# A change to a kernel

A Trainium2 kernel in raw Bass. Each change is traced through the code before it is run; then its result is given, and at the end why.

## The inputs

From the reference program:

~~~python
D_MODEL = 1024
BATCH = 1
SEQ = 512
DEPTH = 2
HEAD_DIM = 64
H_A = 8
KV_RANK = 128
H_IDX = 8
D_IDX = 64
TOPK_MAX = 256
H_B = 8
Q_BLOCK = 128
N_BUCKETS = 32
T5_MAX_DIST = 128
G_C = 8
CHUNK = 128
C_WIDTH = G_C * HEAD_DIM
G_D = 8
D_WIDTH = G_D * HEAD_DIM
CONV_W = 3
D_FF = 2816
N_EVEN = (DEPTH + 1) // 2
N_ODD = DEPTH // 2
ALPHA = (2.0 * DEPTH) ** 0.25
BETA = (8.0 * DEPTH) ** -0.25
LN_EPS = 1e-5
EVEN_WIDTHS = (H_A * HEAD_DIM, KV_RANK, H_IDX * D_IDX, D_IDX, H_IDX,
               H_B * HEAD_DIM, H_B * HEAD_DIM, H_B * HEAD_DIM, H_B)
ODD_WIDTHS = (C_WIDTH, C_WIDTH, D_WIDTH, D_WIDTH, D_WIDTH)
EVEN_PROJ = sum(EVEN_WIDTHS)
ODD_PROJ = sum(ODD_WIDTHS)
EVEN_MIX = H_A * HEAD_DIM + H_B * HEAD_DIM
ODD_MIX = C_WIDTH + D_WIDTH
DEPTH_2 = 1
CTX_LEN = 256
GRID_W = 64
ATT_HEADS = 8
ATT_KV_HEADS = 2
ATT_GROUP = ATT_HEADS // ATT_KV_HEADS
ATT_HEAD_DIM = 64
ATT_WIDTH = ATT_HEADS * ATT_HEAD_DIM
ATT_KV_WIDTH = ATT_KV_HEADS * ATT_HEAD_DIM
ROPE_THETA = 10000.0
def setup_inputs(seed=0):
    out = dict(first_inputs(seed))
    for name, value in second_inputs(seed + 1).items():
        if name != "x":
            out[name + "_2"] = value
    return out
def setup_inputs(seed=0):
    import zlib
    import numpy as np
    out = dict(_drawn_inputs(seed))
    spreads = {}
    factors = {'rel_bias': 3.224,
     'od_sgu_g': 8.0,
     'od_sgu_b': 3.558,
     'ctx_2': 6.271,
     'c_ctx_2': 2.825,
     'b_mod_2': 2.71,
     'g_norm1_2': 8.0,
     'g_q_2': 8.0,
     'g_k_2': 8.0,
     'lb_raw_2': 8.0,
     'g_hg_2': 8.0,
     'g_norm2_2': 8.0,
     'g_final_2': 2.732}
    for name, (base, spread) in spreads.items():
        noise = np.random.default_rng([zlib.crc32(name.encode()), seed]).standard_normal(out[name].shape)
        drawn = base * np.exp(spread * noise) if base else spread * noise
        out[name] = __import__('jax').numpy.asarray(drawn.astype(out[name].dtype))
    for name, factor in factors.items():
        out[name] = (out[name] * factor).astype(out[name].dtype)
    return out
~~~

## The kernel

This version passes the check below. Parts that the changes do not touch are left out, as marked.

~~~python
import math
from contextlib import ExitStack
import concourse.bass as bass
import numpy as np
from concourse import mybir
F32 = mybir.dt.float32
F32R = mybir.dt.float32r
U8 = mybir.dt.uint8
ALU = mybir.AluOpType
ACT = mybir.ActivationFunctionType
AX = mybir.AxisListType
P = 128
D = 1024
KD = D // P
# ... lines 15 to 17 left out
HEADS, HD = 8, 64
D_IDX = 64
# ... lines 20 to 39 left out
RAW, SPLIT = 4, 2
CHUNK = 11 * P
class Weights:
    def __init__(self, signals, dram, kt, before):
        self.dram, self.n, self.kt, self.cols = dram, dram.shape[0], kt, kt * P
        self.before, self.next, self.order = before, None, None
        self.loaded, self.high, self.low, self.used = signals
        self.c0 = before.c0 + before.n if before else 0
        self.l0 = [before.l0[s] + len(range(s, before.n, RAW)) if before else 0 for s in range(RAW)]
        self.freed = [before.c0 + max(range(s, before.n, SPLIT)) + 1 if before else 0 for s in range(SPLIT)]
# ... lines 50 to 56 left out
def build(nc, A, out):
    with ExitStack() as ctx:
# ... lines 59 to 81 left out
        mean_of = keep("mean_of", [P, P])
# ... lines 83 to 88 left out
        bank = [psum[:, b * T:(b + 1) * T] for b in range(8)]
        signals = ([sem(f"w_loaded{s}") for s in range(RAW)], sem("w_high"), sem("w_low"), sem("w_used"))
        W, before = {}, None
        for name, kt in (("ev_in", KD), ("ev_out", KD), ("up0", KD), ("down0", NFF // 2),
                         ("od_in", KD), ("od_out", KD), ("up1", KD), ("down1", NFF // 2),
                         ("sb_in", KD), ("sb_out", KD), ("up2", KD), ("down2", NFF // 2)):
            W[name] = Weights(signals, A[name], kt, before)
            if before:
                before.next = W[name]
            before = W[name]
# ... lines 99 to 101 left out
        def prefetch(sp, w):
            for s in range(RAW):
                if w.before:
                    sp.wait_ge(w.low, w.before.c0 + max(range(s, w.before.n, RAW)) + 1)
# ... lines 106 to 115 left out
        def split_high(act, w, i, j):
# ... lines 117 to 120 left out
            elif w.before:
# ... lines 122 to 163 left out
        class Stage(Part):
# ... lines 165 to 224 left out
            def high(self, act, i, j, ahead):
                if ahead:
                    split_high(act, self.w, i, j + SPLIT)
                elif self.follow:
                    split_high(act, self.follow.w, 0, i * RAW + j + SPLIT - self.w.n)
            def low(self, dve, i, j, ahead):
                if ahead:
                    split_low(dve, self.w, i, j + SPLIT)
                elif self.follow:
# ... lines 234 to 248 left out
        at = ARENA
        hT, at = sb("ev_hT", [P, EV_N, T], at=at)
        near, at = sb("near_bias", [P, HEADS, 2 * P], at=at)
        far, at = sb("far_bias", [P, HEADS], at=at)
        w_uk, at = sb("w_uk", [P, 4, P], at=at)
        w_uv, at = sb("w_uv", [P, HEADS, HD], at=at)
        c_tm, at = sb("c_tm", [P, NB, P], at=at)
        v_tm, at = sb("v_tm", [P, NB, HEADS * HD], at=at)
        wtm, at = sb("wtm", [P, NB, HEADS], at=at)
        fq8, at = sb("fq8", [P, NB, HEADS], at=at)
        cumf, at = sb("cumf", [HEADS, T], at=at)
        causal, at = sb("causal", [P, P], at=at)
        ncum8, at = sb("ncum8", [P, HEADS, T], at=at)
        top8, at = sb("top8", [P, 8], at=at)
# ... lines 263 to 266 left out
        pTa, at = sb("pTa", [P, NB, 4, P], at=at)
        pTb, at = sb("pTb", [P, 2, NB, P], at=at)
        Xa_at = at
        Xa, at = sb("addend", [P, 3, T], at=at)
# ... lines 271 to 336 left out
        with nc.Block() as block:
# ... lines 338 to 365 left out
            def _(pool):
# ... lines 367 to 377 left out
                for u, (kind, i, h) in enumerate(units):
# ... lines 379 to 388 left out
                    else:
                        if h == 0 and i:
                            pool.wait_ge(a["mneg"], i)
                        elif h == 0:
# ... lines 393 to 402 left out
            def _(act):
# ... lines 404 to 413 left out
                act.dma_start(mean_of[:, :], A["mean_of"]).then_inc(s_par, 16)
# ... lines 415 to 417 left out
                def log_gates(part):
                    f = hT[0:HEADS, EV_MISC, :]
                    cf = A["place"]["b_f"]
                    if part == 0:
                        act.wait_ge(s_par, 48)
                        act.wait_ge(acc_free[0], ev.f0[0] + 2)
                        nc.scalar.activation(lf[:, 0, :], f, ACT.Abs, bias=cols[0:HEADS, cf:cf + 1]).then_inc(a["lsig"], 1)
                    elif part == 1:
                        act.wait_ge(a["lsig"], 1)
                        nc.scalar.activation(lf[:, 1, :], lf[:, 0, :], ACT.Exp, scale=-1.0).then_inc(a["lsig"], 1)
                    else:
                        act.wait_ge(a["lsig"], 2)
                        nc.scalar.activation(lf[:, 2, :], lf[:, 1, :], ACT.Ln, bias=1.0).then_inc(a["lsig"], 1)
                def relu(n):
# ... lines 432 to 436 left out
                    nc.scalar.activation(rbuf[:, n % 2, 0:n_w], bank[2 + n % 3][:, 0:n_w], ACT.Relu,
                                         scale=float(D_IDX) ** -0.5).then_inc(a["relu"], 1)
# ... lines 439 to 442 left out
                for c in range(GROUP_FROM):
# ... lines 444 to 461 left out
                    for h in spreads(c):
                        act.wait_ge(a["spread"], h + 1)
                        nc.scalar.activation(ncum8[:, h, :], bank[5][:, :], ACT.Copy, scale=-8.0).then_inc(a["spread_out"], 1)
# ... lines 465 to 467 left out
                def queries_out(i, half):
                    act.wait_ge(a["index"], row_queries(i, half))
                    nc.scalar.activation(qlT[:, i % 2, 4 * half:4 * half + 4, :], bank[6][:, :].rearrange("p (h q) -> p h q", h=4),
                                         ACT.Copy, scale=float(HD) ** -0.5).then_inc(a["relu"], 1)
# ... lines 472 to 487 left out
                def step(s):
                    if s < len(units):
# ... lines 490 to 492 left out
                        nc.scalar.activation(t, t, ACT.Exp, bias=stat[:, 0, s:s + 1], scale=-1.0,
# ... lines 494 to 532 left out
            def _(dve):
# ... lines 534 to 600 left out
                def step(s):
# ... lines 602 to 605 left out
                    if s < len(units):
# ... lines 607 to 612 left out
                        nc.vector.tensor_tensor_reduce(
                            out=tl[:, s % RING, 0:n], in0=logits_bank(s)[:, 0:n], in1=Xa[:, s % 3, 0:n],
                            scale=-1.0 if kind == "a" else -float(HD) ** -0.5, scalar=3.0e38, op0=ALU.add, op1=ALU.min,
# ... lines 616 to 622 left out
                    if s in o_b_low:
                        m, src, count = o_b_low[s]
                        dve.wait_ge(a["o_b_hi"], count)
# ... lines 626 to 650 left out
            def _(pe):
                w = W["ev_in"]
                def index(n):
# ... lines 654 to 656 left out
                    elif n == 0:
# ... lines 658 to 803 left out
        hidH, at = sb("hidH", [P, NFF, T], F32R, at=HID)
        hidL, at = sb("hidL", [P, NFF, T], F32R, at=at)
        scratch = at - 9 * T * 4
        sq, at_s = sb("sq", [P, 2, T], at=scratch)
        rstd, at_s = sb("rstd", [P, T], at=at_s)
        yt, at_s = sb("y", [P, 3, T], at=at_s)
        ht, at_s = sb("h", [P, 3, T], at=at_s)
        zsum, at = sb("zsum", [P, T], at=at)
        ab, at = sb("gate_value", [P, 2, T], at=at)
        hid, at = sb("hid", [P, T], at=at)
# ... lines 814 to 816 left out
        csil, at = sb("c_silu", [P, D], at=MOD)
        cctx, at = sb("cctx_silu", [P, D], at=at)
        mod_raw, at = sb("mod_raw", [P, 2, D], at=at)
        mod_part, at = sb("mod_part", [P, RAW, 2], at=at)
        mod_product = psum[:, 2 * T:2 * T + D]
        mod_in = [sem(f"mod_in{s}") for s in range(2)]
        c_in, c_silu, mod_used, mod_kept, mod_evac = map(sem, ("c_in", "c_silu", "mod_used", "mod_kept", "mod_evac"))
        mod_tiles = modT[:, :, :].rearrange("p (i j) v -> p i j v", j=RAW)
        class Modulation:
            rest, both = mod_n - mod_ctx, mod_ctx
            loops = (mod_n - mod_ctx) // RAW
            def load(self, pool, s, c):
                pool.dma_start(mod_raw[:, s, :], A["mod"][c]).then_inc(mod_in[s], 16)
            def silu(self, act):
                act.wait_ge(c_in, 32)
                nc.scalar.activation(csil[:, :], csil[:, :], ACT.Silu).then_inc(c_silu, 1)
                nc.scalar.activation(cctx[:, :], cctx[:, :], ACT.Silu).then_inc(c_silu, 1)
            def load_rest(self, pool):
                pool.dma_start(csil[:, :], A["c_rows"][0]).then_inc(c_in, 16)
                pool.dma_start(cctx[:, :], A["c_rows"][1]).then_inc(c_in, 16)
                for n in range(2):
                    self.load(pool, n, mod_ctx + n)
                for n in range(2, RAW):
                    pool.wait_ge(mod_used, n - 1)
                    self.load(pool, n % 2, mod_ctx + n)
                with pool.Fori(1, self.loops) as i:
                    for j in range(RAW):
                        pool.wait_ge(mod_used, i * RAW + (j - 1))
                        self.load(pool, j % 2, i * RAW + (mod_ctx + j))
            def load_both(self, pool):
                for n in range(2):
                    pool.wait_ge(mod_used, self.rest - 1 + n)
                    self.load(pool, n, n)
                for n in range(2, self.both):
                    pool.wait_ge(mod_used, self.rest + 2 * (n - 1))
                    self.load(pool, n % 2, n)
            def row_sums(self, s, silu, column):
                return nc.vector.tensor_tensor_reduce(out=mod_product, in0=mod_raw[:, s, :], in1=silu[:, :], scale=1.0, scalar=0.0,
                                                      op0=ALU.mult, op1=ALU.add, accum_out=column)
            def sum_rest(self, dve, i, j):
                dve.wait_ge(mod_in[j % 2], i * 32 + (16 * (j // 2) - 16))
                if j == 0:
                    dve.wait_ge(mod_kept, i)
                if j:
                    dve.wait_ge(mod_used, i * RAW + (j - RAW))
                self.row_sums(j % 2, csil, mod_part[:, j, 0:1]).then_inc(mod_used, 1)
                if j == RAW - 1:
                    dve.wait_ge(mod_used, i * RAW)
                    nc.vector.tensor_copy(mod_tiles[:, i + (mod_ctx // RAW - 1), :, 0], mod_part[:, :, 0]).then_inc(mod_kept, 1)
            def sum_both(self, dve, i, j):
                dve.wait_ge(mod_in[j % 2], i * 32 + (16 * (j // 2) + 8 * self.rest + 16))
                if j == 0:
                    dve.wait_ge(mod_kept, i + (self.loops + 1))
                dve.wait_ge(mod_used, i * (2 * RAW) + (self.rest + 2 * j))
                self.row_sums(j % 2, cctx, mod_part[:, j, 1:2]).then_inc(mod_used, 1)
                dve.wait_ge(mod_used, i * (2 * RAW) + (self.rest + 2 * j + 1))
                self.row_sums(j % 2, csil, mod_part[:, j, 0:1]).then_inc(mod_used, 1)
                if j == RAW - 1:
                    dve.wait_ge(mod_used, i * (2 * RAW) + (self.rest + 2 * RAW))
                    nc.vector.tensor_copy(mod_tiles[:, i, :, :], mod_part[:, :, :]).then_inc(mod_kept, 1)
            def finish(self, dve):
                bm = A["place"]["b_mod"]
                dve.wait_ge(mod_kept, self.loops + self.both // RAW + 1)
                for v, n in enumerate((mod_n, mod_ctx)):
                    nc.vector.tensor_tensor(modT[:, 0:n, v], modT[:, 0:n, v], cols[:, bm:bm + n], ALU.add).then_inc(mod_evac, 1)
                dve.wait_ge(mod_evac, 2)
                for n, (scale, v, g) in enumerate(((8, 0, "g1"), (32, 0, "g2"), (8, 1, "g1"))):
                    g0 = A["place"][g]
                    nc.vector.scalar_tensor_tensor(gmod[:, n, :], modT[:, scale:scale + KD, v], 1.0, cols[:, g0:g0 + KD],
                                                   ALU.add, ALU.mult).then_inc(mod_evac, 1)
        s_zsum = sem("z_summed")
        s_out = sem("stored")
        nm = {n: sem("norm_" + n) for n in ("off", "sq", "zsq", "mean", "mean_sq", "var", "xc", "sum", "rstd", "y", "affine", "high")}
        count = dict.fromkeys([*nm, "zsum", "tap", "conv", "silu", "hid", "hid_hi", "hid_lo", "warm"], 0)
        ff = {n: sem("ffn_" + n) for n in ("tap", "conv", "silu", "hid", "hid_hi", "hid_lo")}
        def load_table(function):
            n, e = take("warm", 1), A["place"]["eps"]
            nc.scalar.activation(warm[:, n:n + 1], cols[:, e:e + 1], function)
        def take(name, n):
            count[name] += n
            return count[name] - n
        zsq, tile_sq = hid, ab
        class Residual(Stage):
            def __init__(self, w, right, per, gate=None, hidden=None, x_base=None, mods=None):
                super().__init__(w, right, per, x_base)
                self.gate, self.hidden, self.mods = gate, hidden, mods
# ... lines 903 to 909 stand in the diff
            def written(self, eng, t):
                i, r = t
                nt = RAW // self.per
                if self.gate is None:
                    eng.wait_ge(nm["off"], i * nt + (self.c["off"] + r + 1))
                eng.wait_ge(acc_free[r % 2], i * (nt // 2) + (self.f0[r % 2] + r // 2 + 2))
            def last_written(self, eng):
                self.written(eng, (self.w.n // RAW, -1))
            def after_tiles(self, eng, body):
                for j in range(RAW):
                    body(0, j, RAW > j and j + SPLIT < self.w.n)
                chunks(eng, self.w.n, body, RAW)
            def gpsimd(self, pool):
                if self.mods:
                    self.mods.load_both(pool)
            def after_chunk(self, pe, j):
                if j == 2 and self.gate is None:
                    pe.wait_ge(acc_free[0], self.f0[0] + 2)
                    nc.tensor.matmul(bank[6][:, :], mean_of[:, :], xT[:, 0, :], start=True, stop=True).then_inc(nm["mean"], 1)
            def tensor(self, pe):
                if self.x_base is not None:
                    self.first_chunks(pe)
                else:
                    for j in range(RAW):
                        self.chunk(pe, 0, j)
                        self.after_chunk(pe, j)
                tiles(pe, self.w.n, lambda i, j: self.chunk(pe, i, j), RAW)
            def square(self, act, i, r):
                nt = RAW // self.per
                self.written(act, (i, r))
                if not (isinstance(i, int) and i * nt + r < 2):
                    act.wait_ge(nm["zsq"], i * nt + (self.c["zsq"] + r))
                nc.scalar.activation(tile_sq[:, r % 2, :], xT[:, i * nt + r, :], ACT.Square).then_inc(nm["sq"], 1)
            def scalar(self, act):
                self.first_high(act)
                def chunk(i, j, ahead):
                    t = j // self.per
                    if isinstance(i, int) and i * RAW + j == self.w.n - 1:
                        load_table(ACT.Ln)
                        self.square(act, i, t)
                        return
                    self.high(act, i, j, ahead)
                    if j % self.per == self.per - 1:
                        if not isinstance(i, int) or i or t >= self.begun:
                            self.square(act, i, t)
                        elif t == self.begun - 1:
                            for n in range(self.begun):
                                self.square(act, 0, n)
                self.after_tiles(act, chunk)
            def vector(self, dve):
                self.first_low(dve)
                if self.hidden is not None:
                    dve.wait_ge(ff["hid_lo"], self.hidden)
                if self.gate is None:
                    nc.vector.memset(zsum[:, :], 0.0).then_inc(s_zsum, 1)
                nc.vector.memset(zsq[:, :], 0.0).then_inc(nm["zsq"], 1)
                nt = RAW // self.per
                def take_off(i, r, scale):
                    dve.wait_ge(nm["mean"], self.c["mean"] + 1)
                    x = xT[:, i * nt + r, :]
                    nc.vector.scalar_tensor_tensor(x, bank[6][:, :], scale, x, ALU.mult, ALU.add).then_inc(nm["off"], 1)
                def add_tile(i, r):
                    self.written(dve, (i, r))
                    dve.wait_ge(s_zsum, i * nt + (self.c["zsum"] + r + 1))
                    nc.vector.tensor_tensor(zsum[:, :], zsum[:, :], xT[:, i * nt + r, :], ALU.add).then_inc(s_zsum, 1)
                def add_square(i, r):
                    dve.wait_ge(nm["sq"], i * nt + (self.c["sq"] + r + 1))
                    dve.wait_ge(nm["zsq"], i * nt + (self.c["zsq"] + r + 1))
                    nc.vector.tensor_tensor(zsq[:, :], zsq[:, :], tile_sq[:, r % 2, :], ALU.add).then_inc(nm["zsq"], 1)
                def chunk(i, j, ahead):
                    b, r = self.bank_of(j), j // self.per
                    first = isinstance(i, int) and i * nt + r < self.begun
                    if self.mods:
                        self.mods.sum_both(dve, i, j)
                    if j % self.per < self.per - 1:
                        self.low(dve, i, j, ahead)
                        return
                    x = xT[:, i * nt + r, :]
                    if not first:
                        add_square(i, r - 1)
                        if self.gate is None:
                            take_off(i, r, -KD / ALPHA)
                            dve.wait_ge(nm["off"], i * nt + (self.c["off"] + r + 1))
                    self.finished(dve, i, j)
                    if self.gate is None:
                        ins = nc.vector.scalar_tensor_tensor(x, x, ALPHA, bank[b][:, :], ALU.mult, ALU.add)
                    else:
                        ins = nc.vector.scalar_tensor_tensor(x, bank[b][:, :], modT[:, i * nt + (self.gate + r), 0:1], x,
                                                             ALU.mult, ALU.add)
                    self.emptied(ins, j)
                    if isinstance(i, int) and i * RAW + j == self.w.n - 1:
                        return
                    self.low(dve, i, j, ahead)
                    if first and r == self.begun - 1:
                        for n in range(self.begun):
                            if self.gate is None:
                                dve.wait_ge(acc_free[n % 2], self.f0[n % 2] + n // 2 + 2)
                                take_off(0, n, -float(KD))
                        for n in range(self.begun):
                            if self.gate is None:
                                add_tile(0, n)
                            if n:
                                add_square(0, n - 1)
# ... lines 1013 to 1018 stand in the diff
                self.low(dve, 0, self.w.n - 1, False)
        def keep_clock(pe, number):
            for _ in range(number):
                nc.tensor.matmul(bank[5][:, 0:P], mean_of[:, :], ident[:, :], start=True, stop=True)
        class Norm(Part):
            def __init__(self, kind, x, gain, shift, eps, right=None, ready=None, n=T, source=None, before=None):
                self.kind, self.x, self.gain, self.shift, self.eps, self.n = kind, x, gain, shift, eps, n
                self.right, self.source, self.before = right, source, before
                ln = kind == "ln"
                self.c = {m: take(m, k) for m, k in (
# ... lines 1029 to 1035 stand in the diff
            def summed(self):
                return self.at("sum", KD - 1 if self.source else 0)
            def full_there(self, eng, t):
                if t % 2 == 0:
                    eng.wait_ge(nm["affine"], self.at("affine", t // 2))
                else:
                    eng.wait_ge(nm["high"], self.at("high", t if self.right else t // 2))
            def full_of(self, t):
                return self.x[:, t, :] if self.kind == "ln" else ht[:, t % 3, 0:self.n]
            def tensor(self, pe):
                if self.c["rstd"]:
                    pe.wait_ge(nm["rstd"], self.c["rstd"])
                if self.kind == "ln":
                    pe.wait_ge(s_zsum, self.zsum)
                    pe.wait_ge(nm["off"], self.before.c["off"] + KD)
                    nc.tensor.matmul(bank[6][:, :], mean_of[:, :], zsum[:, :], start=True, stop=False)
                    self.before.last_written(pe)
                    nc.tensor.matmul(bank[6][:, :], mean_of[:, :], self.x[:, KD - 1, :], start=False, stop=True).then_inc(nm["mean"], 1)
                if self.c["var"] and not self.source:
# ... lines 1055 to 1067 stand in the diff
                                     start=t == 0, stop=t == KD - 1).then_inc(nm["sum"], 1)
            def scalar(self, act):
# ... lines 1070 to 1081 stand in the diff
                    nc.scalar.activation(r, bank[6][:, :], ACT.Square).then_inc(nm["mean_sq"], 1)
                    self.before.last_high(act)
                    act.wait_ge(nm["var"], self.at("var", 0))
                    var = r
                else:
                    if self.before:
                        self.before.last_high(act)
                    act.wait_ge(nm["sum"], self.summed())
                    var = bank[7][:, 0:self.n]
                nc.scalar.activation(r, var, ACT.Ln, bias=cols[:, e:e + 1]).then_inc(nm["rstd"], 1)
                act.wait_ge(nm["rstd"], self.at("rstd", 0))
                nc.scalar.activation(r, r, ACT.Exp, scale=-0.5).then_inc(nm["rstd"], 1)
                if self.right:
                    for t in range(KD):
                        act.wait_ge(nm["y"], self.at("y", t))
                        if t % 2:
                            self.full(act, t)
                        nc.scalar.activation(self.right[0][:, t, :], yt[:, t % 3, 0:self.n], ACT.Identity, bias=self.shift(t),
                                             scale=self.gain(t)).then_inc(nm["high"], 1)
            def full(self, act, t):
                act.wait_ge(nm["y"], self.at("y", t))
                if self.kind == "rms" and t >= 3:
                    act.wait_ge(self.ready[0], self.ready[1] + t - 2)
                ins = nc.scalar.activation(self.full_of(t), yt[:, t % 3, 0:self.n], ACT.Identity, bias=self.shift(t), scale=self.gain(t))
                if not self.right:
                    ins.then_inc(nm["high"], 1)
            def centre(self, dve, t):
                if self.kind == "ln" and t < KD:
                    nc.vector.tensor_tensor(self.x[:, t, :], self.x[:, t, :], bank[6][:, :], ALU.subtract).then_inc(nm["xc"], 1)
            def vector(self, dve):
                if self.kind == "ln":
                    dve.wait_ge(nm["mean_sq"], self.at("mean_sq", 0))
                    self.centre(dve, 0)
                    dve.wait_ge(nm["sum"], self.summed())
                    nc.vector.tensor_tensor(rstd[:, :], bank[7][:, :], rstd[:, :], ALU.subtract).then_inc(nm["var"], 1)
                if self.before:
                    self.before.last_low(dve)
# ... lines 1119 to 1130 stand in the diff
                            continue
                        if self.kind == "ln":
                            dve.wait_ge(nm["xc"], self.at("xc", t))
                        nc.vector.tensor_tensor(yt[:, t % 3, 0:self.n], self.x[:, t, :], rstd[:, 0:self.n], ALU.mult)\
                            .then_inc(nm["y"], 1)
                    if t and self.right:
                        v = t - 1
                        self.full_there(dve, v)
                        dve.wait_ge(nm["high"], self.at("high", v))
                        nc.vector.tensor_tensor(self.right[1][:, v, :], self.full_of(v), self.right[0][:, v, :].bitcast(F32),
                                                ALU.subtract).then_inc(self.ready[0], 1)
                    if t >= 2:
                        self.centre(dve, t + 2)
            def gpsimd(self, pool):
                if self.kind == "final":
                    return
                for t in range(0, KD, 2):
                    pool.wait_ge(nm["y"], self.at("y", t))
                    if self.kind == "rms" and t >= 3:
                        pool.wait_ge(self.ready[0], self.ready[1] + t - 2)
                    nc.gpsimd.tensor_scalar(self.full_of(t), yt[:, t % 3, 0:self.n], self.gain(t), self.shift(t), ALU.mult, ALU.add)\
                        .then_inc(nm["affine"], 1)
        class Up(Stage):
            def __init__(self, w, x_base, taps=None, mods=None):
                super().__init__(w, X, 1, x_base)
                self.taps, self.mods = taps, mods
                conv = taps is not None
                self.c = {n: take(n, m) for n, m in (("tap", 2 * NFF * conv), ("conv", 2 * NFF * conv), ("silu", NFF * conv),
                                                     ("hid", NFF * conv), ("hid_hi", NFF), ("hid_lo", NFF))}
                self.done = self.c["hid_lo"] + NFF
            def pair(self, name, i, j):
                return i * 2 + (self.c[name] + j // 2 + 1)
            def tap(self, i, j, n):
                return col[:, i * (3 * RAW) + (self.taps + 3 * j + n), :]
            def scalar(self, act):
                load_table(ACT.Silu)
                self.first_high(act)
                def tile(i, j, ahead):
                    gate, value = ab[:, 0, :], ab[:, 1, :]
                    if self.taps is None:
                        if j % 2 == 0:
                            self.finished(act, i, j)
                            self.emptied(nc.scalar.activation(gate, bank[0][:, :], ACT.Silu), j)
                    else:
                        if j % 2:
                            act.wait_ge(acc_free[0], self.free_at(i, j - 1) + 1)
                            nc.scalar.activation(gate, gate, ACT.Silu).then_inc(ff["silu"], 1)
                        self.finished(act, i, j)
                        nc.scalar.activation(value if j % 2 else gate, bank[j % 2][:, :], ACT.Copy,
                                             scale=self.tap(i, j, 2)).then_inc(ff["tap"], 1)
                    self.high(act, i, j, ahead)
                    if j % 2:
                        if self.taps is None:
                            act.wait_ge(acc_free[1], self.free_at(i, j) + 1)
                        else:
                            act.wait_ge(ff["hid"], self.pair("hid", i, j))
                        nc.scalar.activation(hidH[:, i * 2 + j // 2, :], hid[:, :], ACT.Copy).then_inc(ff["hid_hi"], 1)
                if self.mods:
                    for j in range(RAW):
                        tile(0, j, True)
                    self.mods.silu(act)
                chunks(act, self.w.n, tile, RAW if self.mods else 0)
            def gpsimd(self, pool):
                if self.mods:
                    self.mods.load_rest(pool)
            def vector(self, dve):
                self.first_low(dve)
                def tile(i, j, ahead):
                    b = j % 2
                    if self.taps is not None:
                        acc, y = bank[b], ab[:, b, :]
                        dve.wait_ge(ff["tap"], i * RAW + (self.c["tap"] + j + 1))
                        nc.vector.scalar_tensor_tensor(y[:, 1:T], acc[:, 0:T - 1], self.tap(i, j, 1), y[:, 1:T],
                                                       ALU.mult, ALU.add).then_inc(ff["conv"], 1)
                        dve.wait_ge(ff["conv"], i * RAW + (self.c["conv"] + j + 1))
                        self.emptied(nc.vector.scalar_tensor_tensor(y[:, 2:T], acc[:, 0:T - 2], self.tap(i, j, 0), y[:, 2:T],
                                                                    ALU.mult, ALU.add), j)
                    if b:
                        if self.taps is None:
                            dve.wait_ge(acc_free[0], self.free_at(i, j - 1) + 1)
                            self.finished(dve, i, j)
                            dve.wait_ge(ff["hid_lo"], self.pair("hid_lo", i, j) - 1)
                            self.emptied(nc.vector.tensor_tensor(hid[:, :], ab[:, 0, :], bank[1][:, :], ALU.mult), j)
                        else:
                            dve.wait_ge(ff["silu"], self.pair("silu", i, j))
                            dve.wait_ge(acc_free[1], self.free_at(i, j) + 1)
# ... lines 1217 to 1276 left out
        csq, at = sb("ctx_square", [P, 2, LC], at=place_c)
        czsq, at = sb("ctx_square_sum", [P, LC], at=at)
        crstd, at = sb("ctx_rstd", [P, LC], at=at)
        cy, at = sb("ctx_y", [P, 2, LC], at=at)
        cfull, at = sb("ctx_full", [P, 2, LC], at=at)
        assert at <= MOD
        cx = {n: sem("ctx_" + n) for n in ("sq", "zsq", "mean", "rstd", "y", "high", "full")}
        class Context:
# ... lines 1285 to 1287 left out
            def square(self, act, t):
                act.wait_ge(s_ctx, 16)
                if t >= 2:
                    act.wait_ge(cx["zsq"], t - 1)
                nc.scalar.activation(csq[:, t % 2, :], cT[:, t, :], ACT.Square).then_inc(cx["sq"], 1)
            def add_square(self, dve, t):
                dve.wait_ge(cx["sq"], t + 1)
                if t == 0:
                    nc.vector.tensor_copy(czsq[:, :], csq[:, 0, :]).then_inc(cx["zsq"], 1)
                else:
                    dve.wait_ge(cx["zsq"], t)
                    nc.vector.tensor_tensor(czsq[:, :], czsq[:, :], csq[:, t % 2, :], ALU.add).then_inc(cx["zsq"], 1)
            def mean(self, pe):
                pe.wait_ge(cx["zsq"], KD)
                nc.tensor.matmul(bank[7][:, 0:LC], mean_of[:, :], czsq[:, :], start=True, stop=True).then_inc(cx["mean"], 1)
            def rstd_log(self, act):
                e = A["place"]["eps"] + 1
                act.wait_ge(cx["mean"], 1)
                nc.scalar.activation(crstd[:, :], bank[7][:, 0:LC], ACT.Ln, bias=cols[:, e:e + 1]).then_inc(cx["rstd"], 1)
            def rstd_exp(self, act):
                act.wait_ge(cx["rstd"], 1)
                nc.scalar.activation(crstd[:, :], crstd[:, :], ACT.Exp, scale=-0.5).then_inc(cx["rstd"], 1)
# ... lines 1310 to 1316 left out
            def high(self, act, t):
# ... lines 1318 to 1320 left out
                nc.scalar.activation(cH[:, t, :], cy[:, t % 2, :], ACT.Identity, bias=modT[:, t, 1:2], scale=gmod[:, 2, t:t + 1])\
# ... lines 1322 to 1335 left out
        od_hT, at = sb("od_hT", [P, OD_N, T], at=ARENA)
        sgu_w, at = sb("sgu_w", [P, HEADS, P], at=at)
        sgu_b, at = sb("sgu_b", [P, 4, P], at=at)
        sgu_g, at = sb("sgu_g", [P, HEADS * HD], at=at)
        vtm, at = sb("v_gated", [P, NB, HEADS * HD], at=at)
        mixb, _ = sb("mixed", [P, 4, T], at=at)
        vsq, at = sb("v_square", [P, NB, HEADS * HD], at=at)
        vst, at = sb("v_stat", [P, 3, NB * HEADS], at=at)
# ... lines 1344 to 1349 left out
        class OddMixer(Project):
# ... lines 1351 to 1400 left out
            def scalar(self, act):
                self.first_high(act)
                k, e = A["place"]["od_conv"], A["place"]["eps"]
                def tap(m):
                    act.wait_ge(o["gz"], m + 1)
                    nc.scalar.activation(od_hT[:, OD_GC + m, :], od_hT[:, OD_Z + m, :], ACT.Copy,
                                         scale=col[:, k + 3 * m + 2, :]).then_inc(o["tap"], 1)
# ... lines 1408 to 1413 left out
                for c in range(OD_N - 1):
# ... lines 1415 to 1417 left out
                    if c == 7:
                        act.wait_ge(o["own"], 7)
                        nc.scalar.activation(vsq[:, :, :], vtm[:, :, :], ACT.Square).then_inc(o["square"], 1)
# ... lines 1421 to 1425 left out
                    if c == 9:
                        act.wait_ge(o["own"], 8)
                        nc.scalar.activation(vst[:, 2, :], vst[:, 1, :], ACT.Ln, bias=cols[:, e:e + 1], scale=1.0 / HD)\
# ... lines 1429 to 1431 left out
                        nc.scalar.activation(vst[:, 2, :], vst[:, 2, :], ACT.Exp, scale=-0.5).then_inc(o["rstd"], 1)
# ... lines 1433 to 1446 left out
            def vector(self, dve):
# ... lines 1448 to 1507 left out
                for c in range(OD_N):
# ... lines 1509 to 1514 left out
                    if 2 <= c < 6:
                        ctx_norm.add_square(dve, 2 * c - 4)
                        ctx_norm.add_square(dve, 2 * c - 3)
# ... lines 1518 to 1529 left out
        def layer(l, out_name, x_base=None, mods=None):
            n = [Residual(W[out_name], X, 1, x_base=x_base)]
            n.append(Norm("ln", xT, param(f"ln_g{l}0"), param(f"ln_b{l}0"), 0, X, (x_ready, take("x_ready", KD)), before=n[0]))
# ... lines 1533 to 1535 left out
        count["x_ready"] = KD
        stages = layer(0, "ev_out", mods=mods)
        stages[0].primed = True
        stages.append(Norm("ln", xT, param("ln_g01"), param("ln_b01"), 0, X, (x_ready, take("x_ready", KD)), before=stages[-1]))
        stages.append(OddMixer(W["od_in"], stages[-1].ready[1]))
        stages += layer(1, "od_out", x_base=stages[-1].x0)
        stages.append(Norm("ln", xT, param("ln_g11"), param("ln_b11"), 0, before=stages[-1]))
        stages.append(Norm("rms", xT, lambda t: gmod[:, 0, t:t + 1], lambda t: modT[:, t, 0:1], 1, X,
                           (x_ready, take("x_ready", KD)), source=stages[-1]))
# ... lines 1545 to 1577 left out
        sb_hT, at = sb("sb_hT", [P, SB_TILES, T], at=ARENA)
        sb_hc, at = sb("sb_hc", [P, CTX_TILES, LC], at=at)
        REGION = at
        kx, at = sb("gla_k", [P, 4, T], at=at)
        mixed, at = sb("gla_mixed", [P, 3, T], at=at)
        ksum, at = sb("gla_key_sum", [P, T], at=at)
        kds, at = sb("gla_keys_decayed", [P, 5 * P], at=at)
        kd_tm, at = sb("gla_kd_tm", [P, 5, P], at=at)
        inside, at = sb("gla_inside", [P, T], at=at)
        LATE = at
        eb, at = sb("gla_since", [P, 3, T], at=at)
        state, at = sb("gla_state", [P, 2, NB, P], at=at)
        aT, at = sb("gla_weights", [P, 2, NB, P], at=at)
        v_tm7, at = sb("gla_v_tm", [P, 2, NB + 2, P], at=at)
        turn64, at = sb("rope_turn", [P, P], at=at)
        mean64, at = sb("mean_of_head", [P, P], at=at)
# ... lines 1594 to 1600 left out
        lbs, at = sb("gla_lb", [P, 6, U7], at=split_at + 3 * CHUNK * 4 + SLACK)
        gain_hg, at = sb("gla_gain", [P, 1], at=at)
        assert at <= split_end
        rope, at = sb("rope", [P, 4, T], at=CTX_AT)
        nrot, at = sb("head_rot", [P, 2, T], at=at)
        nsin, at = sb("head_sin", [P, 2, T], at=at)
        qst, at = [], CTX_AT
# ... lines 1608 to 1612 left out
        kall, at = sb("keys", [P, NK], at=REGION + 2 * T * 4)
        kst, at = sb("keys_split", [P, 2, 2, NK], F32R, at=at)
        vall, at = sb("values", [P, KT, P], at=at)
        st2, at = sb("stat2", [P, 3, 32], at=at)
        assert at <= LATE
        pT2, at = sb("probs_t", [P, KT, 4, P], at=LATE)
        pr2, at = sb("probs2", [P, 4, NK], at=ARENA + 8 * T * 4)
# ... lines 1620 to 1624 left out
        b = {n: sem("sec_" + n) for n in ("scaled", "sq", "mean", "rstd", "gain", "rot", "cos", "sin", "roped", "k_hi", "k_lo", "q_hi",
                                          "q_lo", "v_turned", "v_out", "logits", "max", "exp", "recip", "norm", "prob_t", "prob_out", "pv", "o_hi", "o_lo")}
        g = {n: sem("gla_" + n) for n in (
            "lb", "inside", "sig", "fg", "k", "ln", "scan", "diff", "exp", "mult", "level", "pred", "to_end", "kd", "turned",
            "turned_out", "kv", "state", "ksum", "diag", "diag_out", "o", "sq", "mean", "rstd", "y")}
# ... lines 1630 to 1698 left out
        class SecondMixer(Stage):
# ... lines 1700 to 1719 left out
            def gpsimd(self, pool):
# ... lines 1721 to 1746 left out
                def rotated(v):
                    pool.wait_ge(b["gain"], v + 1)
# ... lines 1749 to 1762 left out
                    nc.gpsimd.tensor_tensor(mk, halves(kx[:, u % 4, :], u, l)[1], ek, ALU.mult).then_inc(g["mult"], 1)
# ... lines 1764 to 1773 left out
            def scalar(self, act):
# ... lines 1775 to 1802 left out
                def prepare(u):
# ... lines 1804 to 1810 left out
                    for p in range(3):
                        c = p + d
                        nc.scalar.activation(kds[:, blk(p)], bx(u)[:, blk(c)], ACT.Exp, bias=bx(u)[:, last(u, c)], scale=-1.0)
                    nc.scalar.activation(kds[:, 3 * P:5 * P], bc(u), ACT.Exp, bias=bc(u)[:, last(u, 0, LC)], scale=-1.0)\
# ... lines 1815 to 1835 left out
                def o_out(hd):
# ... lines 1837 to 1839 left out
                    nc.scalar.activation(osq, bank[7][:, :], ACT.Square, scale=HG_SCALE)
                    nc.scalar.activation(hq(hd), bank[7][:, :], ACT.Copy).then_inc(g["sq"], 1)
                def o_rstd(hd):
# ... lines 1843 to 1845 left out
                    nc.scalar.activation(ors, bank[7][:, :], ACT.Ln, bias=cols[:, e:e + 1]).then_inc(g["rstd"], 1)
                    act.wait_ge(g["rstd"], 2 * hd + 1)
                    nc.scalar.activation(ors, ors, ACT.Exp, scale=-0.5).then_inc(g["rstd"], 1)
# ... lines 1849 to 1872 left out
                def head_square(n):
                    self.there(act, SB_LIST.index(("q", n - 2) if n >= 2 else ("k", 0)))
                    nc.scalar.activation(nrs[n], head_tile(n), ACT.Square).then_inc(b["sq"], 1)
# ... lines 1876 to 1878 left out
                def head_rstd():
                    for n in range(NT):
                        act.wait_ge(b["rstd"], n + 1)
                        nc.scalar.activation(nrs[n], nrs[n], ACT.Ln, bias=cols[:, e:e + 1]).then_inc(b["rstd"], 1)
                    for n in range(NT):
                        act.wait_ge(b["rstd"], NT + n + 1)
                        nc.scalar.activation(nrs[n], nrs[n], ACT.Exp, scale=-0.5).then_inc(b["rstd"], 1)
# ... lines 1886 to 1926 left out
                for u in range(U2 + HIGH + 1):
# ... lines 1928 to 1934 left out
                    if u < U2:
# ... lines 1936 to 1938 left out
                        nc.scalar.activation(pr2[:, u % 4, :], wide[:, logit_cols(u)], ACT.Exp, bias=st2[:, 0, u:u + 1],
# ... lines 1940 to 1951 left out
            def vector(self, dve):
# ... lines 1953 to 2014 left out
                def head_gain(v):
                    n = turned(v)
                    dve.wait_ge(b["sq"], n + 1)
                    nc.vector.tensor_scalar(head_tile(n), head_tile(n), gain_of(n), None, ALU.mult).then_inc(b["gain"], 1)
# ... lines 2019 to 2100 left out
            def tensor(self, pe):
                w = self.w
                self.first_pair(pe)
                def part(c, ctx, k0):
# ... lines 2105 to 2107 left out
                    elif k0 == 0 and CTX_DONE[c] > 1:
# ... lines 2109 to 2150 left out
                def diagonal(hd):
# ... lines 2152 to 2154 left out
                    elif hd:
# ... lines 2156 to 2170 left out
                def mean(hd):
                    pe.wait_ge(g["sq"], hd + 1)
                    nc.tensor.matmul(bank[7][:, :], mean_of[:, :], osq, start=True, stop=True).then_inc(g["mean"], 1)
# ... lines 2174 to 2192 left out
                def head_mean(n):
                    pe.wait_ge(b["sq"], n + 1)
# ... lines 2195 to 2197 left out
                    elif n == 1:
# ... lines 2199 to 2202 left out
                def head_turn(v):
                    pe.wait_ge(b["gain"], v + 1)
# ... lines 2205 to 2223 left out
                def logits(u):
# ... lines 2225 to 2227 left out
                    elif u == 0:
# ... lines 2229 to 2282 left out
        stages.append(Norm("rms", xT, lambda t: gmod[:, 1, t:t + 1], lambda t: modT[:, 24 + t, 0:1], 1, X,
                           (x_ready, take("x_ready", KD)), before=stages[-1]))
        stages.append(Up(W["up2"], stages[-1].ready[1]))
        stages.append(Residual(W["down2"], (hidH, hidL), 2, gate=40, hidden=stages[-1].done))
        stages.append(Norm("final", xT, param("gf"), None, 1, before=stages[-1]))
# ... lines 2288 to 2295 left out
def rope_constants():
# ... lines 2297 to 2309 left out
    scale = np.float32(HD ** -0.5)
    return np.kron(np.eye(2), turn).T, np.stack([c * scale, s * scale, c, s], axis=1)
# ... lines 2312 to 2320 left out
def layout(i):
# ... lines 2322 to 2357 left out
    a["mean_of"] = np.full((P, P), 1.0 / D, np.float32)
# ... lines 2359 to 2414 left out
~~~

## The check

Each version is built for the chip and then run in the instruction-level simulator with its race detector on. The run must end, and the outputs must be finite and agree with the reference within bounds. A version can fail by a data race, a semaphore race, a deadlock, NaN or inf, wrong values, a read of memory that it has not written, or a refusal by the build. The simulator fills memory that was never written with NaN and refuses most reads of bytes that still belong to an earlier tile. The race detector takes semaphore waits and drains, with what follows from them, as order. Queue order serves between TensorE's matmuls and transposes, except in the row-tile case below; on another engine it does not order a compute instruction's write after an earlier compute instruction's read, whatever the distance. It also counts as data races, when nothing orders them, two engines on one PSUM bank and 32-partition quadrant, reads included; two matmuls from different row tiles of one tiling mode into one bank and quadrant; and two Pool instructions in which different Q7 cores both read or both write the same 16 partitions, the cores being counted from each operand's start partition. A wait on an engine's compute instruction covers its earlier compute instructions. Most reads of SBUF or PSUM bytes last written under another tensor's name are refused, padding included.

## Change 1, to the kernel above

~~~diff
--- before.py
+++ after.py
@@ -903,7 +903,7 @@
                 self.begun = 3 if per == 1 else 2
                 ln = gate is None
                 self.c = {n: take(n, m) for n, m in (("zsum", KD * ln), ("mean", 1 * ln), ("off", KD * ln), ("sq", KD),
-                                                     ("zsq", KD))}
+                                                     ("zsq", KD + 1))}
             def right_ready(self, pe, j):
                 if self.hidden is not None:
                     pe.wait_ge(ff["hid_lo"], self.hidden - (self.per - 1 - j) * self.w.kt)
@@ -1013,6 +1013,7 @@
                     elif not first and self.gate is None:
                         add_tile(i, r)
                 self.after_tiles(dve, chunk)
+                add_square(self.w.n // RAW, -1)
             def last_high(self, act):
                 self.high(act, 0, self.w.n - 1, False)
             def last_low(self, dve):
@@ -1029,7 +1030,7 @@
                     ("mean", ln), ("mean_sq", ln), ("var", ln), ("xc", KD * ln), ("rstd", 2),
                     ("high", KD if right else KD // 2 * ln), ("sq", KD if source else 0), ("sum", KD if source else 1),
                     ("y", KD), ("affine", KD // 2 * (kind != "final")))}
-                self.zsum, self.zsq = count["zsum"], count["zsq"]
+                self.zsum, self.zsq, self.squares = count["zsum"], count["zsq"], count["sq"]
                 self.ready = ready
             def at(self, name, t):
                 return self.c[name] + t + 1
@@ -1055,13 +1056,11 @@
                     pe.wait_ge(nm["var"], self.c["var"])
                 if not self.source:
                     pe.wait_ge(nm["zsq"], self.zsq)
-                    nc.tensor.matmul(bank[7][:, :], mean_of[:, :], zsq[:, :], start=True, stop=False)
-                    pe.wait_ge(nm["sq"], self.before.c["sq"] + KD)
-                    nc.tensor.matmul(bank[7][:, :], mean_of[:, :], tile_sq[:, (KD - 1) % 2, :], start=False, stop=True)\
-                        .then_inc(nm["sum"], 1)
+                    nc.tensor.matmul(bank[7][:, :], mean_of[:, :], zsq[:, :], start=True, stop=True).then_inc(nm["sum"], 1)
                     if self.right:
                         keep_clock(pe, 16)
                     return
+                keep_clock(pe, 14)
                 for t in range(KD):
                     pe.wait_ge(nm["sq"], self.at("sq", t))
                     nc.tensor.matmul(bank[7][:, 0:self.n], mean_of[:, :], sq[:, t % 2, 0:self.n],
@@ -1070,12 +1069,13 @@
                 if self.source:
                     load_table(ACT.Ln)
                     for t in range(KD):
+                        act.wait_ge(nm["y"], self.source.at("y", t))
+                        if t >= 2:
+                            act.wait_ge(nm["sum"], self.at("sum", t - 2))
+                        nc.scalar.activation(sq[:, t % 2, 0:self.n], yt[:, t % 3, 0:self.n], ACT.Square, bias=self.source.shift(t),
+                                             scale=self.source.gain(t)).then_inc(nm["sq"], 1)
                         if t % 2:
                             self.source.full(act, t)
-                        self.source.full_there(act, t)
-                        if t >= 2:
-                            act.wait_ge(nm["sum"], self.at("sum", t - 2))
-                        nc.scalar.activation(sq[:, t % 2, 0:self.n], self.x[:, t, :], ACT.Square).then_inc(nm["sq"], 1)
                 e, r = A["place"]["eps"] + self.eps, rstd[:, 0:self.n]
                 if self.kind == "ln":
                     act.wait_ge(nm["mean"], self.at("mean", 0))
@@ -1119,12 +1119,17 @@
                 for t in range(1, 4):
                     self.centre(dve, t)
                 dve.wait_ge(nm["rstd"], self.at("rstd", 1))
+                if self.source:
+                    for t in range(KD - 2, KD):
+                        self.source.full_there(dve, t)
                 for t in range(KD + 1):
                     if t < KD:
                         if t >= 3 and self.kind != "final":
                             self.full_there(dve, t - 3)
                             if self.right:
                                 dve.wait_ge(nm["high"], self.at("high", t - 3))
+                            else:
+                                dve.wait_ge(nm["sq"], self.squares + t - 2)
                         if self.kind == "final":
                             y = self.x[:, t, :]
                             nc.vector.scalar_tensor_tensor(y, y, self.gain(t), rstd[:, :], ALU.mult, ALU.mult).then_inc(nm["y"], 1)
~~~

### Trace

1. The diff, in its order.
 - Residual's `zsq` reservation grows from `KD` to `KD + 1`.
 - Residual.vector gains `add_square(self.w.n // RAW, -1)` after the tiles. It touches `zsq` (`hid`), `tile_sq` (`ab`), and semaphores `sq` and `zsq`.
 - Norm stores `self.squares = count["sq"]`.
 - Norm.tensor reduces bank 7 with one matmul over `zsq`. The second matmul over `tile_sq` and its `sq` wait are removed.
 - The source path gains `keep_clock(pe, 14)` on bank 5.
 - The source path's Act loop squares `yt` with the source's gain and shift, not `self.x`. The `full_there(act, t)` wait is removed.
 - Norm.vector gains two `full_there` waits for a source norm, and a `sq` wait in the no-right case.

2. Indices of the new add. With per 1, nt = 4. The eight output tiles are one chunk each, so w.n = 8 and i = 2, giving tile 2*4 - 1 = 7. With per 2, nt = 2, w.n = 16 and i = 4, giving 4*2 - 1 = 7. The slot is -1 % 2 = 1, where `square` put tile 7. The `sq` wait is c + 8, after all eight squares.

3. Do the `zsq` counts meet? The memset gives c+1. With begun = 3, the first group adds squares 0 and 1, tile 3 adds 2, a middle tile 5 adds 4, and tile 7 adds 6. That is seven adds, so c+8. The new add waits for 7 + c + 1 = c+8 and raises it to c+9, equal to the reservation. With begun = 2, the first group adds square 0 and tiles 2 to 7 add 1 to 6, again seven. The later bases and `self.zsq` come from the same counter. Counts agree.

4. Can the new add block the chain? Act's square of tile 7 waits on `written` and on `zsq` at c+7, the memset plus adds 0 to 5. DVE has issued everything those need before reaching the new add. On PE, the mean matmuls need `zsum`, `off` and `acc_free`, all from earlier DVE work. Act's `mean_sq` needs only that mean. DVE waits for `mean_sq` after the new add, and `sum` needs the add already issued. No cycle.

5. What did the removed `sq` wait on PE protect? The reader of slot 1 is now the DVE add, which waits for `sq` itself. PE's `pe.wait_ge(nm["zsq"], self.zsq)` covers that add, Act waits for `sum`, and DVE waits for `sum` or for the `rstd` that follows it. The next Act write into `ab`, and the next DVE memset or write of `hid`, therefore come after both reads. The total now holds all eight tiles, and `start=True, stop=True` makes one complete group. Same value up to rounding.

6. Is the source's squared value still the right one? The source is the `ln_g11` norm, whose full tile is `scale*y + bias` with `self.gain(t)` and `self.shift(t)`. The new ACTIVATE computes Square of that same expression from the same `yt` slot. The Trainium skill (ScalarE: Activation LUTs) gives `func(scale * in + bias)` with scale and bias allowed as per-partition pointers, so the operands are legal. It waits for `y` before reading, so those bytes were written under the name `yt`.

7. Can DVE overwrite `yt` while Act squares it? The source has no right operand and is not final, so at t = 3 it waits for `squares + 1`, at t = 5 for `squares + 3`, and at t = 7 for `squares + 5`. A plain ln takes no `sq` counts, and the rms norm is constructed next, so `squares` equals that rms norm's `c["sq"]`. Square t-3 ends at c + t - 2, exactly the value. Even tiles read by Pool and odd tiles read by Act's `full` are still covered by `full_there(dve, t - 3)`.

8. Tiles 5, 6 and 7 remain in slots 2, 0 and 1 when the rms norm writes `yt`. Its DVE first waits for `rstd` at its second increment; Act issued that after every square and every odd `full`, and a wait on an engine's compute instruction covers its earlier compute instructions. Pool's read of tile 6 is not covered by that. The new `full_there(dve, 6)` waits for affine at index 3, the fourth and last Pool instruction, and `full_there(dve, 7)` waits for the fourth `high`. These also order the writes of all xT tiles before the rms norm reads `self.x[:, t, :]`, replacing the removed Act wait.

9. Does the source loop deadlock? DVE y0, y1 and y2 need no square. Act squares 0 and 1 and does full 1. Square 2 needs sum 0; PE needs square 0 and `rstd` from the source, already issued by Act. DVE at t = 4 needs full 1 and square 1, at t = 5 affine for tile 2 and square 2, at t = 7 affine for tile 4 and square 4. Square 4 needs y4 and sum 2, both earlier. Square 7 needs y7 and sum 5, and DVE's y7 needs only square 4. The chain always advances.

10. Are the `sq` slots safe? Square t waits for sum t-2 before reusing slot t % 2. Slots 0 and 1 share bytes with `hidL`; the `y` wait follows the source's `rstd`, hence the `sum` matmul behind the down-projection matmuls on PE. Ordered.

11. Could `keep_clock` collide in bank 5? It reads `mean_of` and `ident`, both also used by the existing `keep_clock(pe, 16)`, before and after this point. Layer 1's first ln norm already writes bank 5 after OddMixer, so older readers are behind PE already. Between, Up uses banks 0 and 1, the norms 6 and 7, and Modulation's product banks 2 and 3 in layer 0. `bank_of` is left out, but the down Residual of layer 0 is followed by the same clock matmuls. Later evacuations of bank 5 would wait on later PE matmuls. The printed lines show no clash. In bank 7, the source's PE waits on `rstd`, which follows the DVE variance read, before the first sum.

12. Weighing. No fault followed from any step. The riskiest new access is Act's read of even `yt` tiles beside DVE's slot reuse, closed by `dve.wait_ge(nm["sq"], self.squares + t - 2)` and, at the handover, by the `rstd` and `full_there` waits. The remaining uncertainty is left-out users of bank 5 and of the shared counters. The forecast is a run that ends with matching values.

Verdict before the run: it passes the check (chance of passing: 90 in 100).

### Result

The version passed the check.

## Why change 1 passed

A near version failed with a data race:

~~~text
RaceCondition: Single-core race (core 0)
WRITE(y_3429) without proper synchronization with prior op READ(y_3429) which is Pool instruction #202, but this WRITE is only synchronized with Pool instructions through #201.
[cut]
~~~

From that version to this one:

~~~diff
--- before.py
+++ after.py
@@ -1120,4 +1120,7 @@
                     self.centre(dve, t)
                 dve.wait_ge(nm["rstd"], self.at("rstd", 1))
+                if self.source:
+                    for t in range(KD - 2, KD):
+                        self.source.full_there(dve, t)
                 for t in range(KD + 1):
                     if t < KD:
@@ -1134,6 +1137,4 @@
                         if self.kind == "ln":
                             dve.wait_ge(nm["xc"], self.at("xc", t))
-                        elif self.source:
-                            self.source.full_there(dve, t)
                         nc.vector.tensor_tensor(yt[:, t % 3, 0:self.n], self.x[:, t, :], rstd[:, 0:self.n], ALU.mult)\
                             .then_inc(nm["y"], 1)
~~~

The easiest place to break is the handover of `yt` from the `ln_g11` norm to the rms norm that reads it. `yt` has three slots, so source tile 6, read by Pool, sits in slot 6 % 3 = 0, where the rms norm's DVE writes its tile 0. Of Pool's instructions, the source's own loop at t = 7 waits only for `full_there(dve, 4)`. The rms norm's `rstd` wait covers Act's squares and odd `full` reads, not Pool.

In the original kernel Act ran `self.source.full_there(act, t)` for every tile before its Ln, so `rstd` carried Pool's completion. The change removes that wait and puts `for t in range(KD - 2, KD): self.source.full_there(dve, t)` ahead of the loop; for tile 6 it waits for the fourth `affine`.

The near version called `self.source.full_there(dve, t)` tile by tile, so before its first write it asked only for the first `affine`, which adds nothing to the third that the source's loop had already waited for. Its message, a WRITE of `y_3429` unsynchronized with Pool #202 but covered through #201, likely names the Pool instructions for tiles 6 and 4. The deciding rule comes from the code and the message: a reused slot that a compute instruction writes needs waits or drains, or what follows from them, that cover its last reader on every engine that reads it.

On a chip. No chip run of this version is shown, and a pass in the simulator leaves that open.

The trace in hindsight. The forecast was right. Step 8 decided it: it found that Pool's read of tile 6 is not covered by `rstd` and named the line that covers it, the same fault the near run shows. Step 5, "Act waits for `sum`", is false for the ln kind: Act waits for `var`, which DVE raises after its own `sum` wait. Step 9, "DVE's y7 needs only square 4", is false: it also waits for `affine` of tile 4 and for `xc`; all come earlier, so the chain still advances. Step 11 rested on the left-out `bank_of` and guessed that later evacuations of bank 5 wait on later matmuls; the pass settles that doubt, and the one about shared counters, for the simulator only.

To carry over. When a change removes a wait that another engine's chain passed on, check at the handover between two users of a rotating buffer that the last readers on every engine, Pool included, are waited for before the first slot is rewritten.
